# A change to a kernel

A Trainium2 kernel in raw Bass. Each change is traced through the code before it is run; then its result is given, and at the end why.

## The inputs

From the reference program:

~~~python
D_MODEL = 2048
BATCH = 1
SEQ = 256
DEPTH = 1
CHUNK = 64
N_META = 16
HEAD_DIM = 128
SB_HEADS = 8
FOX_HEADS = 8
SB_WIDTH = SB_HEADS * HEAD_DIM
FOX_WIDTH = FOX_HEADS * HEAD_DIM
MIX_WIDTH = SB_WIDTH + FOX_WIDTH
C_IN = 3 * SB_WIDTH + 4 * FOX_WIDTH + FOX_HEADS
Q_BLOCK = 128
PEER_HEADS = 8
PEER_TOPK = 16
N_KEYS = 128
N_EXPERTS = N_KEYS * N_KEYS
D_KEY = 256
PEER_BLOCK = 128
EPS = 1e-6
N_ATTN_HEADS = 8
ATTN_WIDTH = N_ATTN_HEADS * HEAD_DIM
MOBA_BLOCK = 256
MOBA_TOPK = 3
Q_CHUNK = 32
ROPE_THETA = 10000.0
SSM_WIDTH = D_MODEL // 2
SSM_GROUP = 16
SSM_GROUPS = SSM_WIDTH // SSM_GROUP
SSM_STATE = 64
FFN_HIDDEN = 5632
CONV_WIDTH = 3
N_BRANCHES = 2
N_MOD = 6
IN_WIDTH = 3 * ATTN_WIDTH + SSM_WIDTH + N_BRANCHES * D_MODEL
NEG_INF = -1e30
_drawn_inputs = setup_inputs
def setup_inputs(seed=0):
    out = dict(first_inputs(seed))
    for name, value in second_inputs(seed + 1).items():
        if name != "x":
            out[name + "_2"] = value
    return out
def setup_inputs(seed=0):
    import zlib
    import numpy as np
    out = dict(_drawn_inputs(seed))
    spreads = {}
    factors = {'fox_q_gain': 4.75,
     'fox_k_gain': 5.353,
     'sb_out_gain': 2.991,
     'fox_out_gain': 4.491,
     'norm_ffn': 2.714,
     'b_mod_2': 7.94,
     'norm1_g_2': 8.0,
     'q_norm_g_2': 8.0,
     'k_norm_g_2': 8.0,
     'ssm_lambda_re_2': 64.0,
     'ssm_lambda_im_2': 64.0,
     'ssm_log_dt_2': 64.0,
     'ssm_b_re_2': 64.0,
     'ssm_b_im_2': 64.0,
     'ssm_c_re_2': 64.0,
     'ssm_c_im_2': 64.0,
     'w_glu_2': 3.336,
     'b_glu_2': 196.793,
     'norm2_g_2': 8.0,
     'conv_b_2': 33.473}
    for name, (base, spread) in spreads.items():
        noise = np.random.default_rng([zlib.crc32(name.encode()), seed]).standard_normal(out[name].shape)
        drawn = base * np.exp(spread * noise) if base else spread * noise
        out[name] = __import__('jax').numpy.asarray(drawn.astype(out[name].dtype))
    for name, factor in factors.items():
        out[name] = (out[name] * factor).astype(out[name].dtype)
    return out
~~~

## The kernel

This version passes the check below. Parts that the changes do not touch are left out, as marked.

~~~python
from contextlib import ExitStack, contextmanager
import numpy as np
import concourse.bass as bass
from concourse import mybir
F32 = mybir.dt.float32
F32R = mybir.dt.float32r
I32 = mybir.dt.int32
U32 = mybir.dt.uint32
ALU = mybir.AluOpType
ACT = mybir.ActivationFunctionType
AX = mybir.AxisListType
P = 128
SEQ = 256
META = 16
KEYS = META + SEQ
D = 2048
KC = D // P
HEADS = 8
RING = 4
HALF = 1024
PAIRS = 2
# ... lines 22 to 27 stand in the diff
FC = FFN // P
N_MOD = 6
MOD_FIRST = 3
MOD_RING = 4
MOD_LATE_RING = 2
NEG = -1e30
# ... lines 34 to 38 left out
STREAM = [("w_in", 112), ("w_out", 32), ("w_query", 32), ("peer_u", 256), ("peer_v", 256), ("w_in_2", 128),
          ("w_glu", 8), ("w_attn_br", 16), ("w_ssm_br", 16), ("w_out_2", 32), ("w_up", 176), ("w_down", 88)]
FIRST = {}
_n = 0
for _name, _halves in STREAM:
    FIRST[_name] = _n
# ... lines 45 to 47 left out
class Steps:
    def __init__(self, eng, sem):
        self.eng, self.sem, self.done, self.turn = eng, sem, 0, 0
    def link(self, ins):
        ins.then_inc(self.sem, 1)
        self.done += 1
        self.eng.wait_ge(self.sem, self.turn + self.done)
    @contextmanager
    def loop(self, turns, links):
        with self.eng.Fori(0, turns) as i:
            before, self.turn = self.done, i * links
            yield i
            assert self.done - before == links, (self.done - before, links)
            self.turn = 0
            self.done = before + links * turns
def quarter(q):
    return slice(q * HALF // 2, (q + 1) * HALF // 2)
def build(nc, d, out):
    ctx = ExitStack()
    with ctx:
        def sb(name, shape, dt=F32):
            return ctx.enter_context(nc.sbuf_tensor(name, shape, dt))
        def sem(name):
            return ctx.enter_context(nc.semaphore(name))
        at = -(-nc.sbuf_base // 32) * 32
        arena = sb("arena", [P, 2 * KC * KEYS])
        hhi = nc.alloc_sbuf_tensor_at("hhi", [P, KC, KEYS], F32R, offset=at)
        hlo = nc.alloc_sbuf_tensor_at("hlo", [P, KC, KEYS], F32R, offset=at + KC * KEYS * 4)
        raw = sb("raw", [P, RING, HALF])
        whi = sb("whi", [P, PAIRS, HALF], F32R)
        wlo = sb("wlo", [P, PAIRS, HALF], F32R)
# ... lines 79 to 85 stand in the diff
        vecs = sb("vecs", [P, 240])
        mod = sb("mod", [P, N_MOD * KC])
        gmod = sb("gmod", [P, KC])
        rstd = sb("rstd", [P, 2, KEYS])
        small = sb("small", [P, 44])
        late = sb("late", [P, 768])
        picked = late[:, :].rearrange("p (a b) -> p a b", a=3)
        convw = late[:, 0:352].rearrange("p (a b) -> p a b", a=4)
        posi = late[:, 352:608].bitcast(I32)
        lamp = late[:, 608:768].rearrange("p (a b) -> p a b", a=5)
# ... lines 96 to 102 stand in the diff
            for s in shape:
                n *= s
            assert start + n <= 128 * SEQ
            v = big[:, start:start + n]
            if len(shape) == 1:
# ... lines 108 to 127 left out
        sumf = big[0:HEADS, B1 + 32 * KEYS:B1 + 33 * KEYS]
        pickh = big[0:HEADS, B1 + 33 * KEYS:B1 + 41 * KEYS].rearrange("p (a b) -> p a b", a=HEADS)
        negf = big[0:HEADS, B1 + 41 * KEYS:B1 + 49 * KEYS].rearrange("p (a b) -> p a b", a=HEADS)
        logf = big[0:HEADS, B1 + 49 * KEYS:B1 + 50 * KEYS]
        logt = big[0:HEADS, B1 + 50 * KEYS:B1 + 51 * KEYS]
        def attention_parts(of, at):
            parts, out = [("q", 256), ("k", 384), ("v", 384), ("vn", 384), ("a", 768), ("e", 768), ("L", 768),
                          ("w", 768), ("P", 2 * KEYS), ("PT", 768)], {}
            for n, size in parts:
                out[n] = of[:, at:at + size]
                at += size
            return out
        a1 = [attention_parts(big, B1), attention_parts(arena, 0)]
        sums_of = [small[:, 0:8], small[:, 36:44]]
        ga = region(0, N_SUB, SEQ)
        TAIL = 88
        qx = region(TAIL * SEQ, 16, SEQ)
        sx = region((TAIL + 16) * SEQ, 2, 16, N_SUB)
        T0 = (TAIL + 32) * SEQ
        st = region(T0, 256)
        st2 = region(T0 + 256, 256)
        cand = region(T0 + 512, 256)
        oneh = region(T0 + 768, 16, 16)
# ... lines 151 to 159 stand in the diff
        rs2 = arena[:, 16 * SEQ:32 * SEQ].rearrange("p (a b) -> p a b", a=16)
        cosr = region(B2 + 8192, SEQ)
        sinr = region(B2 + 8448, SEQ)
        angr = region(B2 + 8704, SEQ)
# ... lines 164 to 176 left out
        s5_ang, s5_num = (wide_tile(arena[:, 1024 * k:1024 * (k + 1)]) for k in (0, 1))
        s5_sin = [wide_tile(arena[:, 1024 * k:1024 * (k + 1)]) for k in (2, 3)]
        s5_out = [wide_tile(arena[:, 1024 * k:1024 * (k + 1)]) for k in (4, 5, 6, 7)]
# ... lines 180 to 187 left out
        keysx = region((TAIL - 8) * SEQ, D)
# ... lines 189 to 191 left out
        quarters_used = sem("quarters_used")
# ... lines 193 to 195 left out
        banks_free = sem("banks_free")
# ... lines 197 to 222 left out
        sb_staged, sb_z, sb_soft, sb_v, sb_log, sb_after, sb_logw, sb_expw, sb_w, sb_out = (
            sem("sb_" + n) for n in "staged z soft v log after logw expw w out".split())
        sb_free, fa_free, ma_free = (sem(n + "_free") for n in ("sb", "fa", "ma"))
        fa_staged, fa_scores, fa_v, fa_max, fa_exp, fa_p, fa_pt, fa_ptc, fa_out = (
            sem("fa_" + n) for n in "staged scores v max exp p pt ptc out".split())
        ma_staged, ma_scores, ma_v, ma_max, ma_exp, ma_p, ma_pt, ma_ptc, ma_out = (
            sem("ma_" + n) for n in "staged scores v max exp p pt ptc out".split())
        msq, msum, mvar, mrstd, merged_ready = (sem("m_" + n) for n in "sq sum var rstd ready".split())
        x1_ready = sem("x1_ready")
        keys_in = sem("keys_in")
        sx_done = sem("sx_done")
# ... lines 234 to 240 stand in the diff
        lam_in, lam_a, lam_b, lam_c, lam_d = (sem("l_" + n) for n in "in a b c d".split())
        bc_in = [sem(f"s5_bcin{s}") for s in range(2)]
        s5_z, s5_xp = sem("s5_z"), sem("s5_xp")
        bc_used, s5_lam, s5_raw, s5_u, s5_bu, s5_angr, s5_sinr, s5_x, s5_y, s5_ys, s5_gel = (
            sem("s5_" + n) for n in "bcused lam raw u bu ang sin x y ys gelu".split())
# ... lines 246 to 249 left out
        up_pre, up_silu, act_ready = (sem("up_" + n) for n in "pre silu ready".split())
# ... lines 251 to 255 left out
        def _(sp):
            sp.dma_start(x0[:, :, :], d["x"]).then_inc(x_in, 16)
            sp.dma_start(vecs[:, :], d["vecs"]).then_inc(vecs_in, 16)
            sp.dma_start(wf[:, :, :], d["w_f"]).then_inc(vecs_in, 16)
            for name, halves in STREAM:
                with sp.Fori(0, halves // RING) as g:
# ... lines 262 to 268 left out
        def _(pool):
            s = Steps(pool, pool_steps)
            s.link(pool.memset(ident[:, :], 0.0))
            s.link(pool.memset(later[:, :], 1.0))
            s.link(pool.memset(swap[:, :], 0.0))
            s.link(pool.memset(causal[:, :, :], 0.0))
            s.link(pool.memset(seen[:, :, :], 1.0))
            s.link(pool.affine_select(out=ident[:, :], in_=ident[:, :], compare_op=ALU.not_equal, fill=1.0,
                                      base=0, pattern=[[-1, P]], channel_multiplier=1))
            s.link(pool.affine_select(out=later[:, :], in_=later[:, :], compare_op=ALU.is_gt, fill=0.0,
                                      base=0, pattern=[[-1, P]], channel_multiplier=1))
            for shift in (64, -64):
                s.link(pool.affine_select(out=swap[:, :], in_=swap[:, :], compare_op=ALU.not_equal, fill=1.0,
                                          base=shift, pattern=[[-1, P]], channel_multiplier=1))
            s.link(pool.affine_select(out=causal[:, :, :], in_=causal[:, :, :], compare_op=ALU.is_ge, fill=NEG,
                                      base=META, pattern=[[P, 2], [-1, KEYS]], channel_multiplier=1))
            s.link(pool.affine_select(out=seen[:, :, :], in_=seen[:, :, :], compare_op=ALU.is_gt, fill=0.0,
                                      base=META, pattern=[[-P, 3], [1, SEQ]], channel_multiplier=-1))
            pool.iota(ramp[:, :], pattern=[[1, SEQ]], base=0, channel_multiplier=0,
                      allow_small_or_imprecise_dtypes=True).then_inc(consts_ready, 1)
            with pool.Fori(0, MOD_FIRST) as part:
                for kc in range(KC):
                    pool.wait_ge(modw_used, part * KC + kc + 1)
                    pool.dma_start(modring[:, kc % MOD_RING, :],
                                   d["w_mod"][part * KC + kc]).then_inc(modw_in[kc % MOD_RING], 16)
            pool.wait_ge(mod_summed, 1)
            s.link(pool.memset(pickh[:, :, :], 0.0))
# ... lines 296 to 307 stand in the diff
                    pool.wait_ge(modw_used, part * KC + (kc + MOD_RING - MOD_LATE_RING + 1))
                    pool.dma_start(modlring[:, kc % MOD_LATE_RING, :],
                                   d["w_mod"][part * KC + kc]).then_inc(modl_in[kc % MOD_LATE_RING], 16)
            pool.wait_ge(ma_out, HEADS)
# ... lines 312 to 318 left out
            with pool.Fori(0, 3) as g:
# ... lines 320 to 327 left out
        def _(pe):
            def sum_features(of, n, bank, width, at, sem_in, value, sem_out):
                pe.wait_ge(sem_in, value)
                for c in range(n):
                    last = pe.matmul(PS[:, bank, at:at + width], ones[:, :], of[:, c, :], start=c == 0, stop=c == n - 1)
                last.then_inc(sem_out, 1)
            def three(out, hi, lo, rhi, rlo, start, stop, **more):
                pe.matmul(out, hi, rhi, start=start, stop=False, **more)
# ... lines 336 to 345 stand in the diff
                            for kc in range(8):
                                if kc % 4 == 0:
                                    pe.wait_ge(lo_ready, g * 16 + 2 * (RING + h0_ + 2 * c + half) + kc // 4 + 1)
                                at_ = slice(kc * P, (kc + 1) * P)
                                last = three(PS[:, c, 0:width], whi[:, half, at_], wlo[:, half, at_],
                                             hhi[:, half * 8 + kc, o:], hlo[:, half * 8 + kc, o:],
# ... lines 352 to 357 stand in the diff
                    for c in range(8):
                        pe.wait_ge(banks_free, g * 8 + (chunk0 + c + 1))
                        for kc in range(8):
                            if kc % 4 == 0:
                                pe.wait_ge(lo_ready, g * 16 + 2 * (RING + h0_ + c) + kc // 4 + 1)
                            at_ = slice(kc * P, (kc + 1) * P)
                            last = three(PS[:, c % 4, 0:SEQ], whi[:, c % 2, at_], wlo[:, c % 2, at_],
                                         hhi[:, base + kc, META:], hlo[:, base + kc, META:], kc == 0, kc == 7)
                            if kc % 4 == 3:
                                last.then_inc(quarters_used, 1)
            def spread(name, turns, first, staged):
                h0_ = FIRST[name]
                def body(g, opening):
                    for b in range(4):
                        pe.wait_ge(stage_lo, g * 4 + (staged + b + 1))
                        for half in range(2):
                            for m in range(8):
# ... lines 375 to 378 left out
                                last = three(PS[:, mm // 2, (mm % 2) * SEQ:(mm % 2 + 1) * SEQ], whi[:, half, at_],
                                             wlo[:, half, at_], hhi[:, b % 2, META:], hlo[:, b % 2, META:],
                                             opening and b == 0 and mm % 2 == 0, False, skip_group_check=True)
                                if m % 4 == 3:
                                    last.then_inc(quarters_used, 1)
                if first:
                    body(0, True)
                with pe.Fori(1 if first else 0, turns) as g:
                    body(g, False)
            def spread_tokens(name, turns, staged):
                h0_ = FIRST[name]
                def body(g, opening):
                    for b in range(4):
                        opens = opening and b == 0
                        pe.wait_ge(stage_lo, g * 4 + (staged + b + 1))
                        for half in range(2):
                            for q in range(2):
                                pe.wait_ge(lo_ready, g * 16 + 2 * (RING + h0_ + 2 * b + half) + q + 1)
                                for t in range(2):
                                    o_ = slice(META + t * P, META + (t + 1) * P)
                                    bank = PS[:, t * 4 + half * 2 + q, :]
# ... lines 400 to 403 left out
                                last.then_inc(quarters_used, 1)
# ... lines 405 to 407 left out
            def softmax_heads(a, keys, kbase, src, staged, scores, v_ready, p_ready, pt, ptc, done, decays):
                nk = -(-keys // P)
                width = [min(P, keys - P * j) for j in range(nk)]
# ... lines 411 to 438 left out
                def sums_of_values(g):
                    for b in range(2):
# ... lines 441 to 446 left out
                        last.then_inc(done, 1)
# ... lines 448 to 468 left out
            pe.wait_ge(banks_free, 4 + 56)
# ... lines 470 to 507 left out
            with pe.Fori(0, HEADS // 2 - 1) as g:
# ... lines 509 to 511 left out
            sb_later(HEADS // 2 - 1)
            sb_sums(HEADS // 2 - 1)
            pe.wait_ge(stage_zero, 1)
            softmax_heads(a1, KEYS, 32, p1, fa_staged, fa_scores, fa_v, fa_p, fa_pt, fa_ptc, fa_out, True)
            for part in range(2):
                pe.wait_ge(msq, 2)
                for c in range(8):
                    last = pe.matmul(PS[:, 7, part * SEQ:(part + 1) * SEQ], ones[:, :],
                                     sq1[:, part * 8 + c, 0:SEQ], start=c == 0, stop=c == 7)
                last.then_inc(msum, 1)
            pe.wait_ge(in_ready, SPLITS["merged"])
            dense("w_out", 56, SEQ)
            sum_features(sq0[:, :, META:], KC, 7, SEQ, 0, squares, 2, sums)
            pe.wait_ge(in_ready, SPLITS["h2"])
            dense("w_query", 72, SEQ)
            pe.wait_ge(banks_free, 4 + 88)
            pe.wait_ge(keys_in, 16)
            for n in range(8):
                t, q4 = n // 4, n % 4
                for k in range(4):
                    hp = q4 * 4 + k
                    last = pe.matmul(PS[:, n, k * P:(k + 1) * P], qx[:, hp, t * P:(t + 1) * P],
# ... lines 534 to 553 stand in the diff
            for c in range(KC):
                for t in range(2):
                    last = pe.transpose(PS[:, c // 2, (c % 2) * SEQ + t * P:(c % 2) * SEQ + (t + 1) * P],
                                        acc_t[:, t, c * P:(c + 1) * P], ident[:, :])
                if c % 2 == 1:
# ... lines 559 to 562 left out
            dense("w_in_2", 216, SEQ)
            pe.wait_ge(head_sq, 2)
            pe.wait_ge(banks_free, 4 + 280)
# ... lines 566 to 572 left out
            with pe.Fori(0, 8) as g:
# ... lines 574 to 577 left out
            def project(g, c):
                pe.wait_ge(bc_in[c % 2], (g + c // 2) * 32 + 32)
                pe.wait_ge(s5_u, g * 2 + (c + 1))
                for q in range(4):
                    for part in range(2):
                        last = pe.matmul(PS[:, q, part * SEQ:(part + 1) * SEQ],
                                         bst[32 * q:32 * q + 32, c % 2, part, :], ust[32 * q:32 * q + 32, :],
# ... lines 585 to 606 left out
            pe.wait_ge(banks_free, 4 + 288)
# ... lines 608 to 618 left out
        def _(sc):
            s = Steps(sc, act_steps)
            f = sc.activation
            def split(g, first, n):
                for k in range(2):
                    m = first + n + k
                    sc.wait_ge(raw_in[m % RING], g * 32 + 16 * (m // RING + 1))
                    for q in range(2):
                        sc.wait_ge(quarters_used, g * 16 + (2 * m + q + 1))
                        f(whi[:, m % PAIRS, quarter(q)], raw[:, m % RING, quarter(q)], ACT.Copy).then_inc(hi_ready, 1)
            def copy_out(name, chunk0, tiles, at, dst, func, width):
                with sc.Fori(0, tiles // 4) as g:
                    for k in range(4):
                        split(g, FIRST[name] + 2 * at, 2 * k + 2)
                        sc.wait_ge(quarters_used, g * 16 + 2 * (PAIRS + FIRST[name] + 2 * (at + k + 1)))
                        f(dst(g * 4 + (at + k)), PS[:, k, 0:width], func).then_inc(banks_free, 1)
# ... lines 635 to 643 left out
            def spread_in(name, turns, of, staged, last):
                def body(g, end):
                    for k in range(4):
                        if not (end and k == 3):
                            sc.wait_ge(quarters_used, g * 16 + 2 * (PAIRS + FIRST[name] + 2 * k))
                            f(hhi[:, (k + 1) % 2, META:], of(g * 4 + (k + 1)), ACT.Copy).then_inc(stage_hi, 1)
                        if not (end and last and k == 3):
                            split(g, FIRST[name], 2 * k + 2)
                f(hhi[:, 0, META:], of(0), ACT.Copy).then_inc(stage_hi, 1)
# ... lines 653 to 655 left out
            def root(n):
                sc.wait_ge(var_ready, n)
                f(rstd[:, 0, :], rstd[:, 0, :], ACT.Sqrt).then_inc(rstd_ready, 1)
# ... lines 659 to 682 left out
            f(small[:, 8:24], vecs[:, V_C:V_C + KC], ACT.Silu).then_inc(c_ready, 1)
            f(sq0[:, :, :], x0[:, :, :], ACT.Square).then_inc(squares, 1)
            root(1)
            for m in range(2):
                sc.wait_ge(raw_in[m], 16)
                sc.wait_ge(quarters_used, 2 * m + 2)
# ... lines 689 to 692 left out
            sc.wait_ge(banks_free, 4 + 56)
# ... lines 694 to 700 left out
            f(logt, logt, ACT.Ln, bias=1.0).then_inc(flog_ln, 1)
            with s.loop(HEADS // 2, 4) as g:
                for b in range(2):
# ... lines 704 to 707 left out
                    f(a1[b]["e"], a1[b]["e"], ACT.Ln, bias=1.0).then_inc(sb_soft, 1)
# ... lines 709 to 717 left out
            f(sq1[:, 0:8, 0:SEQ], p1[:, 0:8, META:], ACT.Square).then_inc(msq, 1)
            f(sq1[:, 8:16, 0:SEQ], p1[:, 24:32, META:], ACT.Square).then_inc(msq, 1)
# ... lines 720 to 722 left out
            f(rstd[:, :, 0:SEQ], rstd[:, :, 0:SEQ], ACT.Sqrt).then_inc(mrstd, 1)
            split_input(SPLITS["h"], hm, 0, 4, META)
            split_only("w_out", 16)
            sc.wait_ge(banks_free, 4 + 72)
            f(sq0[:, :, META:], xT[:, :, META:], ACT.Square).then_inc(squares, 1)
            sc.dma_start(d["x1"], xT[:, :, META:]).then_inc(x1_saved, 16)
            root(2)
            split_input(SPLITS["merged"], hm, 0, 4, META)
# ... lines 731 to 736 left out
            def gelus(g, start, k):
                split(g, FIRST["peer_u"] + 2 * start, 2 * k + 2)
                sc.wait_ge(quarters_used, g * 16 + 2 * (PAIRS + FIRST["peer_u"] + 2 * (start + k + 1)))
                f(ga[:, g * 4 + (start + k), :], PS[:, k, 0:SEQ], ACT.Gelu).then_inc(banks_free, 1)
            def gelu_out(start, turns):
                with sc.Fori(0, turns) as g:
                    for k in range(4):
                        gelus(g, start, k)
            with sc.Fori(0, 16) as u:
                gelus(u, 0, 0)
                gelus(u, 0, 1)
                gelus(u, 0, 2)
# ... lines 749 to 757 stand in the diff
                sc.wait_ge(quarters_used, 2 * (PAIRS + FIRST["w_in_2"]) - 3 + q)
                f(acc_t[:, 0, q * 512:(q + 1) * 512], PS[:, q, :], ACT.Copy).then_inc(acc_copied, 1)
            sc.wait_ge(quarters_used, 2 * (PAIRS + FIRST["w_in_2"]))
            sc.dma_start(x2[:, :, :], d["x1"]).then_inc(x1_back, 16)
# ... lines 762 to 768 left out
            split_input(SPLITS["h2"], h2b, 0, 4, META)
            copy_out("w_in_2", 216, 32, 0, lambda c: p2[:, c, :], ACT.Copy, SEQ)
            copy_out("w_in_2", 216, 32, 32, lambda c: p2[:, c, :], ACT.Sigmoid, SEQ)
            sc.wait_ge(banks_free, 4 + 280)
# ... lines 773 to 777 left out
            s.link(f(cosr, angr, ACT.Sin, scale=0.5))
# ... lines 779 to 785 left out
            f(sq2[:, 13, 0:32], lamp[:, 4, :], ACT.Sin, scale=0.5).then_inc(lam_c, 1)
            sc.wait_ge(s5_lam, 1)
            def angles(g, c):
                for q in range(4):
                    f(s5_num[:, q, :], ramp[:, :], ACT.Copy, scale=lamp[:, 2, bass.ds(g * 8 + (c * 4 + q), 1)])
                for q in range(4):
                    last = f(s5_ang[:, q, :], ramp[:, :], ACT.Copy,
                             scale=lamp[:, 4, bass.ds(g * 8 + (c * 4 + q), 1)])
# ... lines 794 to 800 left out
                f(s5_cos[c % 2], s5_cos[c % 2], ACT.Copy, scale=-2.0, bias=1.0).then_inc(s5_sinr, 1)
            def gelu(g, c):
# ... lines 803 to 814 left out
            for k in range(8):
                if k % 2 == 0:
                    split(0, FIRST["w_glu"], k + 2)
                sc.wait_ge(quarters_used, 2 * (PAIRS + FIRST["w_glu"] + k + 1))
                f(glug[:, k, :], PS[:, k % 4, 0:SEQ], ACT.Sigmoid,
                  bias=vecs[:, V_BGLU + k:V_BGLU + k + 1]).then_inc(banks_free, 1)
# ... lines 821 to 825 left out
            sc.wait_ge(banks_free, 4 + 336)
# ... lines 827 to 829 left out
            with sc.Fori(0, 22) as g:
                for k in range(4):
                    split(g, FIRST["w_up"], 2 * k + 2)
                    sc.wait_ge(quarters_used, g * 16 + 2 * (PAIRS + FIRST["w_up"] + 2 * (k + 1)))
                    sc.wait_ge(act_ready, g * 2 + k // 2 + 1)
                    f(cva if k % 2 == 0 else cgt, PS[:, k, 0:SEQ], ACT.Identity,
                      scale=convw[:, 2, bass.ds(g * 4 + k, 1)], bias=convw[:, 3, bass.ds(g * 4 + k, 1)]).then_inc(up_pre, 1)
                    if k % 2 == 1:
                        sc.wait_ge(banks_free, g * 4 + (4 + 336 + k + 1))
# ... lines 839 to 842 left out
        def _(dv):
# ... lines 844 to 849 left out
            def split(g, first, n):
                for k in range(2):
                    m = first + n + k
                    for q in range(2):
                        dv.wait_ge(hi_ready, g * 16 + (2 * m + q + 1))
                        dv.tensor_tensor(wlo[:, m % PAIRS, quarter(q)], raw[:, m % RING, quarter(q)],
                                         whi[:, m % PAIRS, quarter(q)], ALU.subtract).then_inc(lo_ready, 1)
# ... lines 857 to 866 left out
            def spread_in(name, turns, of, staged, last):
# ... lines 868 to 876 left out
                dv.tensor_tensor(hlo[:, 0, META:], of(0), hhi[:, 0, META:], ALU.subtract).then_inc(stage_lo, 1)
# ... lines 878 to 880 left out
            def normalise(turn, width, x, h, group0, gain, shift=None):
# ... lines 882 to 884 left out
                dv.reciprocal(rstd[:, 0, 0:width], rstd[:, 1, 0:width]).then_inc(var_ready, 1)
# ... lines 886 to 890 left out
                for c in range(KC):
# ... lines 892 to 896 left out
                    if c % 4 == 3:
                        dv.memset(small[:, 26:27], 0.0).then_inc(in_f32, 1)
                        dv.wait_ge(in_f32, group0 + c // 4 + 1)
                split_input(group0, h, 0, 4, o)
            def head_norms(turn, sq, rs, src, base, width, gains):
                for n in range(16):
                    dv.wait_ge(head_sum, turn * 16 + n + 1)
                    dv.tensor_scalar(rs[:, n, :], PS[:, n % 4, 0:width], 1.0 / P, EPS, ALU.mult, ALU.add).then_inc(head_var, 1)
# ... lines 905 to 913 left out
            def softmax_heads(a, keys, src, qbase, vbase, o, staged, scores, mx, ex, p_ready, done, free):
# ... lines 915 to 921 left out
                def heads(g, last):
# ... lines 923 to 934 left out
                    for b in range(2):
                        dv.wait_ge(done, g * 2 + (b + 1))
# ... lines 937 to 941 left out
                dv.wait_ge(free, HEADS + 2)
# ... lines 943 to 949 left out
            dv.memset(small[:, 26:27], 0.0).then_inc(lo_ready, 2 * RING)
            dv.memset(gmod[:, 15:16], 0.0).then_inc(quarters_used, 2 * PAIRS)
            dv.memset(small[:, 27:28], 0.0).then_inc(banks_free, 4)
            dv.memset(small[:, 28:29], 0.0).then_inc(modw_used, MOD_RING)
            for n, one in enumerate((s5_gel, sb_free, sb_free, fa_free, fa_free, ma_free, ma_free, rot_done, act_ready)):
                dv.memset(gmod[:, n:n + 1], 0.0).then_inc(one, 1)
            dv.memset(small[:, 29:30], 0.0).then_inc(consts_ready, 1)
# ... lines 957 to 962 left out
            done = 0
            with dv.Fori(0, MOD_FIRST) as part:
                for kc in range(KC):
                    split(part * 4, 0, 2 * kc + 2)
                    dv.wait_ge(modw_in[kc % MOD_RING], part * (KC // MOD_RING * 16) + (kc // MOD_RING + 1) * 16)
                    dv.wait_ge(modw_used, part * KC + (kc + MOD_RING))
# ... lines 969 to 982 left out
            dv.tensor_scalar(logf, PS[0:HEADS, 5, 0:KEYS], vecs[0:HEADS, V_BF:V_BF + 1], None, ALU.add).then_inc(flog_in, 1)
# ... lines 984 to 993 left out
            def sb_stage(g, ahead):
                for b in range(2):
                    n = 2 * ahead + b
                    dv.tensor_scalar(a1[b]["q"], p1[:, g * 2 + n, META:], SCALE, None, ALU.mult).then_inc(sb_staged, 1)
                    move(a1[b]["k"][:, 0:KEYS], p1[:, g * 2 + (n + 8), :]).then_inc(sb_staged, 1)
                    move(a1[b]["v"][:, 0:KEYS], p1[:, g * 2 + (n + 16), :]).then_inc(sb_staged, 1)
            def sb_heads(g, last):
# ... lines 1001 to 1009 left out
                for b in range(2):
                    after = PS[:, 3 * b:3 * b + 2, :].rearrange("p a b -> p (a b)")[:, 0:768]
# ... lines 1012 to 1019 left out
                for b in range(2):
                    dv.wait_ge(sb_out, g * 2 + (b + 1))
                    move(p1[:, g * 2 + b, META:], PS[:, 6 + b, 0:SEQ]).then_inc(sb_free, 1)
# ... lines 1023 to 1026 left out
            dv.wait_ge(sb_free, HEADS + 2)
            softmax_heads(a1, KEYS, p1, 24, 40, META, fa_staged, fa_scores, fa_max, fa_exp, fa_p, fa_out, fa_free)
            dv.memset(small[:, 26:27], 0.0).then_inc(fa_staged, 1)
# ... lines 1030 to 1032 left out
            dv.reciprocal(rstd[:, :, 0:SEQ], rs1[:, 0:2, 0:SEQ]).then_inc(mvar, 1)
# ... lines 1034 to 1040 left out
            dv.memset(small[:, 26:27], 0.0).then_inc(in_f32, 4)
            split_input(SPLITS["h"], hm, 0, 4, META)
            dv.wait_ge(x0_again, 16)
            with dv.Fori(0, 4) as g:
                for k in range(4):
                    split(g, FIRST["w_out"], 2 * k + 2)
                    dv.wait_ge(quarters_used, g * 16 + 2 * (PAIRS + FIRST["w_out"] + 2 * (k + 1)))
                    dv.tensor_tensor(xT[:, g * 4 + k, META:], xT[:, g * 4 + k, META:], PS[:, k, 0:SEQ],
                                     ALU.add).then_inc(banks_free, 1)
            dv.wait_ge(banks_free, 4 + 72)
# ... lines 1051 to 1054 left out
            with s.loop(16, 28) as u:
# ... lines 1056 to 1058 left out
                for side, v in ((0, v1), (1, v2)):
# ... lines 1060 to 1064 left out
                    dv.max_index(idx[:, side, 0:8], v[:, 0:8], a)
# ... lines 1066 to 1069 left out
                    link(dv.max_index(idx[:, side, 8:16], v[:, 8:16], b))
                link(dv.tensor_copy(small_t[:, 3:5, :], idx[:, 0:2, :]))
                split(u, FIRST["peer_u"], 4)
                c3 = cand.rearrange("p (a b) -> p a b", a=16)
                link(dv.tensor_tensor(c3, v1.unsqueeze(2).to_broadcast([P, 16, 16]),
                                      v2.unsqueeze(1).to_broadcast([P, 16, 16]), ALU.add))
                hold()
                link(dv.max(vb[:, 0:8], cand))
                link(dv.tensor_scalar(small[:, 6:7], vb[:, 0:1], -1.0, None, ALU.mult))
# ... lines 1079 to 1084 left out
                dv.memset(small[:, 26:27], 0.0).then_inc(best_ready, 1)
                link(dv.max_index(idx[:, 2, 8:16], vb[:, 8:16], st2))
                split(u, FIRST["peer_u"], 6)
# ... lines 1088 to 1090 left out
                for side in range(2):
                    link(dv.tensor_tensor(oneh, ramp[:, 0:16].unsqueeze(1).to_broadcast([P, 16, 16]),
                                          small_t[:, 5 + side, :].unsqueeze(2).to_broadcast([P, 16, 16]), ALU.is_equal))
                    link(dv.tensor_tensor(oneh, oneh, small_t[:, 3 + side, :].unsqueeze(1).to_broadcast([P, 16, 16]),
                                          ALU.mult))
                    link(dv.tensor_reduce(small_t[:, 7 + side, :], oneh, AX.X, ALU.add))
                split(u, FIRST["peer_u"], 8)
                dv.wait_ge(best_exp, u + 1)
                link(dv.reciprocal(small[:, 27:28], small[:, 7:8]))
# ... lines 1100 to 1139 stand in the diff
                dv.wait_ge(quarters_used, 2 * (PAIRS + FIRST["w_in_2"]) - 3 + q)
                move(acc_t[:, 1, q * 512:(q + 1) * 512], PS[:, 4 + q, :]).then_inc(acc_copied, 1)
            dv.wait_ge(x1_back, 16)
            dv.wait_ge(acc_turned, 8)
            link(dv.tensor_tensor(x2[:, :, :], x2[:, :, :], PS[:, :, :].rearrange("p a (b t) -> p (a b) t", b=2), ALU.add))
            dv.memset(small[:, 26:27], 0.0).then_inc(experts_done, 1)
            dv.memset(small[:, 27:28], 0.0).then_inc(x2_ready, 1)
            link(dv.scalar_tensor_tensor(gmod[:, :], mod[:, 16:32], 1.0, vecs[:, V_N1:V_N1 + KC], ALU.add, ALU.mult))
            normalise(3, SEQ, x2, h2b, SPLITS["h2"], lambda c: gmod[:, c:c + 1], lambda c: mod[:, c:c + 1])
            with dv.Fori(0, N_MOD - MOD_FIRST) as part:
                for kc in range(KC):
                    split(part * 5, FIRST["w_in_2"], 2 * (kc + (kc + 3) // 4) + 2)
                    dv.wait_ge(modl_in[kc % MOD_LATE_RING],
                               part * (KC // MOD_LATE_RING * 16) + (kc // MOD_LATE_RING + 1) * 16)
                    dv.wait_ge(modw_used, part * KC + (MOD_FIRST * KC + kc + MOD_RING))
                    if kc == 0:
                        i = dv.tensor_scalar(modlate[:, part, :], modlring[:, 0, :], small[:, 8:9], None, ALU.mult)
                    else:
                        i = dv.scalar_tensor_tensor(modlate[:, part, :], modlring[:, kc % MOD_LATE_RING, :],
                                                    small[:, 8 + kc:9 + kc], modlate[:, part, :], ALU.mult, ALU.add)
                    i.then_inc(modw_used, 1)
                    if kc % 4 == 0:
                        split(part * 5, FIRST["w_in_2"], 2 * (kc + (kc + 3) // 4 + 1) + 2)
            split(15, FIRST["w_in_2"], 2)
            split(15, FIRST["w_in_2"], 4)
            split(15, FIRST["w_in_2"], 6)
            split(15, FIRST["w_in_2"], 8)
# ... lines 1167 to 1178 left out
            with s.loop(8, 4) as g:
                for b in range(2):
                    dv.wait_ge(swapped, g * 2 + b + 1)
                    link(dv.tensor_tensor(numr, PS[:, b, 0:SEQ], sinr, ALU.mult))
# ... lines 1183 to 1188 stand in the diff
            sn, sh = sq2[:, 12, 0:32], sq2[:, 13, 0:32]
            cre, cim = small2[:, 0, :], small2[:, 1, :]
            dv.wait_ge(lam_a, 1)
            link(dv.tensor_tensor(mag, lr, dt, ALU.mult))
# ... lines 1193 to 1214 left out
            dv.memset(small[:, 26:27], 0.0).then_inc(s5_lam, 1)
            wide = lambda v, g, c: v[:, bass.ds(g * 8 + c * 4, 4)].unsqueeze(2).to_broadcast([P, 4, 32])
            bre = PS[:, 0:4, 0:SEQ]
            bim = PS[:, 0:4, SEQ:]
            def output(g, c):
                dv.wait_ge(s5_y, g * 2 + (c + 1))
                dv.wait_ge(s5_gel, g * 2 + c + 1)
                link(dv.scalar_tensor_tensor(ysum, p2[:, g * 2 + (c + 24), :], vecs[:, bass.ds(g * 2 + (c + V_D), 1)],
                                             PS[:, 4, 0:SEQ], ALU.mult, ALU.add))
                dv.memset(small[:, 27:28], 0.0).then_inc(s5_ys, 1)
            def chunk(g, c, first=False, last=False):
# ... lines 1226 to 1248 left out
                dv.memset(small[:, 28:29], 0.0).then_inc(s5_z, 1)
# ... lines 1250 to 1271 left out
            dv.memset(small[:, 26:27], 0.0).then_inc(in_f32, 2)
# ... lines 1273 to 1276 left out
            with dv.Fori(0, 2) as g:
                for k in range(8):
                    if k % 2 == 0:
                        split(g, FIRST["w_attn_br"], k + 2)
                    dv.wait_ge(quarters_used, g * 16 + 2 * (PAIRS + FIRST["w_attn_br"] + k + 1))
                    dv.tensor_tensor(h2b[:, g * 8 + k, :], PS[:, k % 4, 0:SEQ], p2[:, g * 8 + (32 + k), :],
                                     ALU.mult).then_inc(banks_free, 1)
            dv.wait_ge(banks_free, 4 + 304)
            link(dv.tensor_tensor(p2[:, 24:32, :], p2[:, 24:32, :], glug[:, :, :], ALU.mult))
            dv.memset(small[:, 27:28], 0.0).then_inc(in_f32, 1)
            split_input(SPLITS["ya"], p2[:, 24:32, :], 0, 8, META)
            with s.loop(2, 8) as g:
                for k in range(8):
                    if k % 2 == 0:
                        split(g, FIRST["w_ssm_br"], k + 2)
                    dv.wait_ge(quarters_used, g * 16 + 2 * (PAIRS + FIRST["w_ssm_br"] + k + 1))
                    dv.tensor_tensor(mtmp[:, k % 2, :], PS[:, k % 4, 0:SEQ], p2[:, g * 8 + (48 + k), :],
                                     ALU.mult).then_inc(banks_free, 1)
                    dv.wait_ge(banks_free, g * 8 + (4 + 304 + k + 1))
                    link(dv.tensor_tensor(h2b[:, g * 8 + k, :], h2b[:, g * 8 + k, :], mtmp[:, k % 2, :], ALU.add))
            dv.memset(small[:, 26:27], 0.0).then_inc(in_f32, 2)
            split_input(SPLITS["ys"], h2b, 0, 8, META)
            with dv.Fori(0, 4) as g:
                for k in range(4):
                    split(g, FIRST["w_out_2"], 2 * k + 2)
                    dv.wait_ge(quarters_used, g * 16 + 2 * (PAIRS + FIRST["w_out_2"] + 2 * (k + 1)))
                    dv.scalar_tensor_tensor(x2[:, g * 4 + k, :], PS[:, k, 0:SEQ], mod[:, bass.ds(g * 4 + (32 + k), 1)],
                                            x2[:, g * 4 + k, :], ALU.mult, ALU.add).then_inc(banks_free, 1)
            dv.wait_ge(banks_free, 4 + 336)
            link(dv.scalar_tensor_tensor(gmod[:, :], mod[:, 64:80], 1.0, vecs[:, V_N2:V_N2 + KC], ALU.add, ALU.mult))
            normalise(4, SEQ, x2, h2b, SPLITS["m2"], lambda c: gmod[:, c:c + 1], lambda c: mod[:, 48 + c:49 + c])
            with s.loop(22, 4) as g:
                for k in range(4):
# ... lines 1310 to 1314 left out
                    dv.scalar_tensor_tensor(dst[:, 2:], PS[:, k, 0:SEQ - 2], convw[:, 0, bass.ds(g * 4 + k, 1)],
                                            dst[:, 2:], ALU.mult, ALU.add).then_inc(banks_free, 1)
                    if k % 2 == 1:
                        dv.wait_ge(banks_free, g * 4 + (4 + 336 + k + 1))
# ... lines 1319 to 1321 left out
            dv.wait_ge(quarters_used, 2 * (PAIRS + TOTAL))
# ... lines 1323 to 1325 left out
            dv.memset(small[:, 26:27], 0.0).then_inc(y_ready, 16)
INPUTS = ("x", "vecs", "convw", "w_f", "keys", "pos", "lam", "s5_b", "s5_c", "w_mod") + tuple(n for n, _ in STREAM)
def kernel(x, meta_tokens, norm_mix, w_in, b_forget, fox_q_gain, fox_k_gain, sb_out_gain, fox_out_gain, w_out,
# ... lines 1329 to 1342 left out
    rows = np.concatenate([np.asarray(meta_tokens), np.asarray(x)[0]], axis=0)
# ... lines 1344 to 1379 left out
    for part, (b, c) in enumerate(((ssm_b_re_2, ssm_c_re_2), (ssm_b_im_2, ssm_c_im_2))):
# ... lines 1381 to 1398 left out
~~~

## The check

Each version is built for the chip and then run in the instruction-level simulator with its race detector on. The run must end, and the outputs must be finite and agree with the reference within bounds. A version can fail by a data race, a semaphore race, a deadlock, NaN or inf, wrong values, a read of memory that it has not written, or a refusal by the build. The simulator fills memory that was never written with NaN and refuses most reads of bytes that still belong to an earlier tile.

## Change 1, to the kernel above

~~~diff
--- before.py
+++ after.py
@@ -22,6 +22,8 @@
 SCALE = float(P) ** -0.5
 EPS = 1e-6
 TOPK = 16
+GATED = 68
+BESIDE = 128 - GATED
 N_SUB = 128
 SLOTS = HEADS * TOPK
 FFN = 5632
@@ -79,7 +81,9 @@
         big = sb("big", [P, 128 * SEQ])
         ident = sb("ident", [P, P])
         ones = sb("ones", [P, P])
-        later = sb("later", [P, P])
+        scrap = sb("scrap", [P, SEQ])
+        later = scrap[:, 0:P]
+        wf = scrap[:, P:].rearrange("p (a b) -> p a b", a=KC)
         swap = sb("swap", [P, P])
         ramp = sb("ramp", [P, SEQ])
         causal = sb("causal", [P, 2, KEYS])
@@ -96,7 +100,6 @@
         small_t = sb("small_t", [P, 10, 16])
         small2 = sb("small2", [P, 2, 32])
         idx = sb("idx", [P, 3, 16], U32)
-        wf = sb("wf", [P, KC, HEADS])
         PS = ctx.enter_context(nc.psum_tensor("PS", [P, 8, 512], F32))
         def region(start, *shape):
             n = 1
@@ -151,9 +154,10 @@
         sel = region(T0 + 1024, 3, 2, SLOTS)
         sel8 = region(T0 + 1024, 3, 2 * HEADS, TOPK)
         best = region(T0 + 1024 + 768, 16)
-        hTf = arena
-        oneA = hTf[:, 0:2048].rearrange("p (g t i) -> p g t i", g=4, t=4)
-        oneB = hTf[:, 2048:4096].rearrange("p (g t i) -> p g t i", g=4, t=4)
+        rows_one = rstd[:, :, :].rearrange("p a b -> p (a b)")[:, 0:512].rearrange("p (t i) -> p t i", t=4)
+        cols_one = causal[:, :, :].rearrange("p a b -> p (a b)")[:, 0:512].rearrange("p (t i) -> p t i", t=4)
+        rows_end = arena[:, 1088:3136].rearrange("p (b t i) -> p b t i", b=4, t=4)
+        cols_end = arena[:, 5440:7488].rearrange("p (b t i) -> p b t i", b=4, t=4)
         p2 = region(0, 64, SEQ)
         B2 = 64 * SEQ
         sq2 = arena[:, 0:16 * SEQ].rearrange("p (a b) -> p a b", a=16)
@@ -234,7 +238,9 @@
         sx_copied = sem("sx_copied")
         best_ready, best_exp, picks_done, picks_turned, picks_ready = (
             sem("pk_" + n) for n in "best exp done turned ready".split())
-        hots, weighted, gates_done, gates_used = (sem("g_" + n) for n in "hots weighted done used".split())
+        cols_hot, rows_hot, gates_done, gates_used, gelu_used = (
+            sem("g_" + n) for n in "cols rows done used gelu".split())
+        causal_again = sem("causal_again")
         experts_done = sem("experts_done")
         x2_ready = sem("x2_ready")
         ang_ready, sin_ready, rot_sq, swapped, rot_done = (sem("r_" + n) for n in "ang sin sq swapped done".split())
@@ -296,12 +302,10 @@
             pool.affine_select(out=pickh[:, :, :], in_=pickh[:, :, :], compare_op=ALU.not_equal, fill=1.0,
                                base=0, pattern=[[-1, HEADS], [0, KEYS]],
                                channel_multiplier=1).then_inc(stage_zero, 1)
-            with pool.Fori(0, SEQ // 16) as g:
-                for b in range(4):
-                    pool.wait_ge(hots, g * 8 + b * 2 + 2)
-                    pool.tensor_tensor(oneA[:, b, :, :], oneA[:, b, :, :],
-                                       picked[:, 2, bass.ds(g * 16 + b * 4, 4)].unsqueeze(2).to_broadcast([P, 4, P]),
-                                       ALU.mult).then_inc(weighted, 1)
+            pool.wait_ge(gates_done, BESIDE)
+            s.link(pool.memset(causal[:, :, :], 0.0))
+            pool.affine_select(out=causal[:, :, :], in_=causal[:, :, :], compare_op=ALU.is_ge, fill=NEG,
+                               base=META, pattern=[[P, 2], [-1, KEYS]], channel_multiplier=1).then_inc(causal_again, 1)
             pool.wait_ge(in_ready, SPLITS["h3"])
             with pool.Fori(MOD_FIRST, N_MOD) as part:
                 for kc in range(KC):
@@ -336,10 +340,13 @@
                 pe.matmul(out, hi, rlo, start=False, stop=False, **more)
                 return pe.matmul(out, lo, rhi, start=False, stop=stop, **more)
             def dense(name, chunk0, width, turns=None):
+                n = dict(STREAM)[name] // 8
+                with pe.Fori(*(turns or (0, n))) as g:
+                    dense_turn(name, chunk0, width, g)
+            def dense_turn(name, chunk0, width, g, after=None):
                 h0_ = FIRST[name]
                 o = KEYS - width
-                n = dict(STREAM)[name] // 8
-                with pe.Fori(*(turns or (0, n))) as g:
+                if True:
                     for c in range(4):
                         pe.wait_ge(banks_free, g * 4 + (chunk0 + c + 1))
                         for half in range(2):
@@ -352,6 +359,8 @@
                                              half == 0 and kc == 0, half == 1 and kc == 7)
                                 if kc % 4 == 3:
                                     last.then_inc(quarters_used, 1)
+                        if after is not None:
+                            after(c)
             def dense_half(name, chunk0, base):
                 h0_ = FIRST[name]
                 with pe.Fori(0, dict(STREAM)[name] // 8) as g:
@@ -534,20 +543,27 @@
                                      keysx[:, hp * P:(hp + 1) * P], start=True, stop=True)
                 last.then_inc(sx_done, 1)
             pe.wait_ge(sx_copied, 8)
-            dense("peer_u", 88, SEQ, (0, TAIL // 4))
+            dense("peer_u", 88, SEQ, (0, GATED // 4))
             pe.wait_ge(picks_done, 48)
             for n in range(6):
                 pe.transpose(PS[:, 4 + n // 4, (n % 4) * P:(n % 4 + 1) * P], sel[:, n % 3, n // 3, :],
                              ident[:, :]).then_inc(picks_turned, 1)
-            dense("peer_u", 88, SEQ, (TAIL // 4, N_SUB // 4))
-            with pe.Fori(0, SEQ // 16) as g:
-                for b in range(4):
-                    pe.wait_ge(weighted, g * 4 + b + 1)
-                    pe.wait_ge(gates_used, g * 4 + b + 1)
-                    for k in range(4):
-                        last = pe.matmul(PS[:, b, k * P:(k + 1) * P], oneA[:, b, k, :], oneB[:, b, k, :],
-                                         start=True, stop=True)
-                    last.then_inc(gates_done, 1)
+            def gate_sums(bank, rows, cols):
+                for k in range(4):
+                    last = pe.matmul(PS[:, bank, k * P:(k + 1) * P], rows[:, k, :], cols[:, k, :], start=True, stop=True)
+                last.then_inc(gates_done, 1)
+            with pe.Fori(GATED // 4, N_SUB // 4) as g:
+                def gates_beside(k):
+                    pe.wait_ge(rows_hot, g * 4 + (k + 1 - GATED))
+                    pe.wait_ge(cols_hot, g * 4 + (k + 1 - GATED))
+                    pe.wait_ge(gates_used, g * 4 + (k + 1 - GATED))
+                    gate_sums(4 + k, rows_one, cols_one)
+                dense_turn("peer_u", 88, SEQ, g, gates_beside)
+            for k in range(4):
+                pe.wait_ge(rows_hot, BESIDE + min(k + 1, 2))
+                pe.wait_ge(cols_hot, BESIDE + k + 1)
+                pe.wait_ge(gates_used, BESIDE + k + 1)
+                gate_sums(4 + k, rows_end[:, k, :, :], cols_end[:, k, :, :])
             pe.wait_ge(gates_used, 4 + SEQ // 4)
             spread_tokens("peer_v", N_SUB // 4, 0)
             pe.wait_ge(acc_copied, 8)
@@ -749,9 +765,30 @@
                 sc.wait_ge(best_ready, u + 1)
                 f(best, best, ACT.Exp, bias=small[:, 6:7], accum_out=small[:, 7:8]).then_inc(best_exp, 1)
                 gelus(u, 0, 3)
-            gelu_out(64, (TAIL - 64) // 4)
+            gelu_out(64, (GATED - 64) // 4)
             sc.wait_ge(picks_ready, 6)
-            gelu_out(TAIL, (N_SUB - TAIL) // 4)
+            for c in range(GATED, N_SUB):
+                b = c - GATED
+                if b > 0:
+                    sc.wait_ge(gates_done, b)
+                for k in range(4):
+                    i = f(rows_one[:, k, :], ramp[:, 0:P], ACT.Abs, scale=-1.0, bias=picked[:, 0, 4 * b + k:4 * b + k + 1])
+                s.link(i)
+                f(rows_one, rows_one, ACT.Relu, scale=-1.0, bias=1.0).then_inc(rows_hot, 1)
+                split(0, FIRST["peer_u"], 2 * c + 2)
+                sc.wait_ge(quarters_used, 2 * (PAIRS + FIRST["peer_u"] + 2 * (c + 1)))
+                if b > 0:
+                    if b > 1:
+                        sc.wait_ge(gelu_used, b - 1)
+                    f(scrap[:, 0:4 * b], PS[:, c % 4, 0:4 * b], ACT.Gelu)
+                f(ga[:, c, 4 * b:], PS[:, c % 4, 4 * b:SEQ], ACT.Gelu).then_inc(banks_free, 1)
+            sc.wait_ge(quarters_used, 2 * (PAIRS + FIRST["peer_v"]))
+            for k in range(2):
+                for t in range(4):
+                    token = 4 * (BESIDE + k) + t
+                    i = f(rows_end[:, k, t, :], ramp[:, 0:P], ACT.Abs, scale=-1.0, bias=picked[:, 0, token:token + 1])
+                s.link(i)
+                f(rows_end[:, k, :, :], rows_end[:, k, :, :], ACT.Relu, scale=-1.0, bias=1.0).then_inc(rows_hot, 1)
             sc.wait_ge(gates_used, 4 + SEQ // 4)
             spread_in("peer_v", N_SUB // 4, lambda j: ga[:, j, :], 0, False)
             for q in range(4):
@@ -1100,40 +1137,56 @@
                 link(dv.tensor_scalar(small_t[:, 9, :], best, small[:, 27:28], None, ALU.mult))
                 for c in range(3):
                     move(sel8[:, c, u, :], small_t[:, 7 + c, :]).then_inc(picks_done, 1)
-            with dv.Fori(16, TAIL // 4) as g:
+            with dv.Fori(16, GATED // 4) as g:
                 for k in range(4):
                     split(g, FIRST["peer_u"], 2 * k + 2)
+            dv.memset(small[:, 26:27], 0.0).then_inc(gates_used, 4)
             dv.wait_ge(picks_turned, 6)
             for n in range(6):
                 dv.tensor_copy(picked[:, n % 3, (n // 3) * P:(n // 3 + 1) * P],
                                PS[:, 4 + n // 4, (n % 4) * P:(n % 4 + 1) * P]).then_inc(picks_ready, 1)
-            with dv.Fori(TAIL // 4, N_SUB // 4) as g:
+            dv.wait_ge(picks_ready, 6)
+            def hot_cols(b, to):
                 for k in range(4):
-                    split(g, FIRST["peer_u"], 2 * k + 2)
-            dv.wait_ge(picks_ready, 6)
+                    t = 4 * b + k
+                    i = dv.tensor_scalar(to[:, k, :], ramp[:, 0:P], picked[:, 1, t:t + 1], picked[:, 2, t:t + 1],
+                                         ALU.is_equal, ALU.mult)
+                return i
+            def apply_gates(b, made):
+                dv.wait_ge(gates_done, b + 1)
+                of = PS[:, 4 + b % 4, :].rearrange("p (t j) -> p j t", t=4)
+                i = dv.tensor_tensor(ga[:, 0:made, 4 * b:4 * b + 4], ga[:, 0:made, 4 * b:4 * b + 4], of[:, 0:made, :], ALU.mult)
+                if made < N_SUB:
+                    i = dv.tensor_copy(ga[:, made:, 4 * b:4 * b + 4], of[:, made:, :])
+                i.then_inc(gates_used, 1)
+            def gate_late(c):
+                n = 4 * (c - GATED)
+                dv.tensor_tensor(ga[:, c, 0:n], ga[:, c, 0:n], scrap[:, 0:n], ALU.mult).then_inc(gelu_used, 1)
+            for c in range(GATED, N_SUB):
+                b = c - GATED
+                if b > 0:
+                    dv.wait_ge(gates_done, b)
+                hot_cols(b, cols_one).then_inc(cols_hot, 1)
+                if b > 0:
+                    dv.wait_ge(banks_free, 4 + 88 + c)
+                    if b > 1:
+                        gate_late(c - 1)
+                    apply_gates(b - 1, c)
+                split(0, FIRST["peer_u"], 2 * c + 2)
+            dv.wait_ge(quarters_used, 2 * (PAIRS + FIRST["peer_v"]))
+            for k in range(4):
+                i = hot_cols(BESIDE + k, cols_end[:, k, :, :])
+                if k >= 2:
+                    for t in range(4):
+                        token = 4 * (BESIDE + k) + t
+                        i = dv.tensor_scalar(rows_end[:, k, t, :], ramp[:, 0:P], picked[:, 0, token:token + 1], None, ALU.is_equal)
+                i.then_inc(cols_hot, 1)
             dv.wait_ge(banks_free, 4 + 216)
-            dv.wait_ge(quarters_used, 2 * (PAIRS + FIRST["peer_v"]))
-            dv.memset(small[:, 26:27], 0.0).then_inc(gates_used, 4)
-            def one_hots(g, b):
-                for side, one in ((1, oneB), (0, oneA)):
-                    dv.tensor_tensor(one[:, b % 4, :, :], ramp[:, 0:P].unsqueeze(1).to_broadcast([P, 4, P]),
-                                     picked[:, side, bass.ds(g * 16 + b * 4, 4)].unsqueeze(2).to_broadcast([P, 4, P]),
-                                     ALU.is_equal).then_inc(hots, 1)
-            def apply_gates(g, b):
-                dv.wait_ge(gates_done, g * 4 + b + 1)
-                part = ga[:, :, bass.ds(g * 16 + b * 4, 4)]
-                dv.tensor_tensor(part, part, PS[:, b, :].rearrange("p (t j) -> p j t", t=4),
-                                 ALU.mult).then_inc(gates_used, 1)
-            one_hots(0, 0)
-            one_hots(0, 1)
-            with dv.Fori(0, SEQ // 16 - 1) as g:
-                for b in range(4):
-                    one_hots(g, b + 2)
-                    apply_gates(g, b)
-            for b in range(4):
-                if b < 2:
-                    one_hots(SEQ // 16 - 1, b + 2)
-                apply_gates(SEQ // 16 - 1, b)
+            gate_late(N_SUB - 1)
+            apply_gates(BESIDE - 1, N_SUB)
+            dv.wait_ge(gelu_used, BESIDE - 1)
+            for k in range(4):
+                apply_gates(BESIDE + k, N_SUB)
             dv.wait_ge(gates_used, 4 + SEQ // 4)
             spread_in("peer_v", N_SUB // 4, lambda j: ga[:, j, :], 0, False)
             for q in range(4):
@@ -1183,6 +1236,7 @@
                     link(dv.tensor_tensor(p2[:, g * 2 + b, :], p2[:, g * 2 + b, :], cosr, ALU.mult))
                     dv.tensor_tensor(p2[:, g * 2 + b, :], p2[:, g * 2 + b, :], numr, ALU.add).then_inc(rot_done, 1)
                     dv.wait_ge(rot_done, g * 2 + b + 2)
+            dv.wait_ge(causal_again, 1)
             softmax_heads(a2, SEQ, p2, 0, 16, 0, ma_staged, ma_scores, ma_max, ma_exp, ma_p, ma_out, ma_free)
             lr, li, dt, mag, phi = (lamp[:, k, :] for k in range(5))
             t = [sq2[:, 8 + k, 0:32] for k in range(4)]
~~~

### Trace

1. The diff, hunk by hunk.
- Constants GATED = 68, BESIDE = 60.
- `later` and `wf` become the halves of one `scrap` [P, 256]; the old `wf` tensor goes.
- `rows_one` lies on rstd (512 of 544 columns), `cols_one` on causal (512 of 544), and `rows_end` and `cols_end` on arena 1088:3136 and 5440:7488. oneA and oneB go.
- Semaphores cols_hot, rows_hot, gelu_used and causal_again appear; hots and weighted go.
- Pool: the weighting loop goes, and causal is rebuilt after gates_done 60.
- PE: `dense` is factored into `dense_turn` with a hook. Gate sums go to banks 4..7 beside chunks 68..127, and four more follow.
- ACT: builds row one-hots and splits each chunk's gelu between scrap and ga.
- DVE: builds column one-hots, and adds apply_gates(b, made) and gate_late.
- DVE waits causal_again before the last attention.

2. Sizes. `scrap[:, P:]` has 128 columns = KC * HEADS = 16 * 8. The largest gelu in scrap is 4 * 59 = 236 columns, within 256. The space change is a saving. `later` and `wf` serve the first block's attention and forget gate in the printed lines, long before chunk 69 first writes scrap. Some of their reads are left out.

3. Arena overlap. hhi is arena 0:4352 and hlo 4352:8704. Do the end one-hots hit live operands? ACT and DVE both wait `quarters_used, 2 * (PAIRS + FIRST["peer_v"])`, so every peer_u matmul is done. Stages 0 and 1 of spread_in use 0:544 and 4352:4896, below 1088 and 5440. Closed.

4. PE trips. Chunk 68 is g=17, k=0, with waits of 1 on rows_hot, cols_hot and gates_used, bank 4. The initial 4 in gates_used now comes before the picked copies out of banks 4 and 5. Can gate 0 overwrite them? rows_hot 1 follows ACT's `wait_ge(picks_ready, 6)`, so no. Gate 4 (bank 4 again) needs gates_used 5, which is apply 0. At the end, gate 60 needs gates_used 61, or 57 applies, the last being apply 56, the previous user of bank 4. Total 4 + 64 = 68 = `4 + SEQ // 4`. Closed.

5. Weight splits. Chunk c's turn splits halves 2c+2 and 2c+3; chunk 67 split 136 and 137 for chunk 68, and chunk 127 splits 256 and 257, the first of peer_v. With g=0, m is absolute, and raw_in waits 16*(m//4+1), which equals the looped formula.

6. Deadlock? DVE turn c waits gates_done b (PE, after chunk c-1) and banks_free 92+c (gelu of c-1). ACT's gelu c-1 needs PE chunk c-1 and gelu_used b-2, which is gate_late(c-2), issued in DVE turn c-1. PE chunk c needs the split of DVE turn c-1. PE gate b needs the one-hots made at the head of turn c on both engines, before anything that depends on gate b. Every edge goes backward; no cycle. The tail is similar: rows_hot reaches 62, matching `BESIDE + min(k + 1, 2)`, and cols_hot reaches 64.

7. Values. Relu(1 - |picked0 - ramp|) is an exact one-hot for integers. The weight moves from rows to columns, leaving the product unchanged. For chunk c, blocks 0..b-1 get raw gates by the copies with made <= c, and scrap holds the gelu of tokens 0:4b. The rest is gelu in ga, multiplied by later applies. Chunk 69: apply(0, 69) copies its gate for tokens 0:4, gelu writes ga from token 4, and gate_late(69) multiplies 0:4. Correct if executed in order.

8. Overlay on big. Copies reach chunks up to 127, over sel, sx and qx. Their readers ended before picks_turned 6, which DVE has waited for. Closed.

9. Restored state. Pool rebuilds causal after gates_done 60, when PE has read the last cols_one, and DVE waits causal_again before using it. rstd is next written by normalise(3), after all gates. Closed.

10. scrap reuse. ACT at b=2 waits gelu_used 1 before overwriting scrap, and gate_late(69) supplies it. The unsemaphored scrap gelu precedes the ga gelu that increments banks_free; the Trainium skill's ScalarE queue is strict FIFO, so its increment stands for both. Closed.

11. The gate_late read-after-write on DVE. In turn c=69, `dv.tensor_copy(ga[:, made:, 4 * b:4 * b + 4], of[:, made:, :])` with b=0, made=69 writes ga[:, 69, 0:4] and increments gates_used to 5. In turn c=70, gate_late(69) reads and writes ga[:, 69, 0:4]. Which wait seen by DVE implies that the copy completed?
- `dv.wait_ge(gates_done, 2)`: PE's gate 1 needs gates_used 2, already met by the initial 4; it also needs cols_hot 2, from the head of turn 69, before the copy.
- `dv.wait_ge(banks_free, 92 + 70)`: gelu of chunk 69 comes after its matmuls, which use the split of turn 68, also before the copy.
- The split of turn 69 waits hi_ready, from ACT's split, which depends on chunk 69's matmuls. Its own lo_ready increments follow the copy, but feed chunk 70, which nothing before gate_late(69) awaits.
No wait covers the copy.

12. Middle and last trips. At c=100 (b=32), gate_late(99) reads blocks 0..30. Block 30 was copied in turn 99. Block 29 is covered, since gate_late(98) came after its copy, ACT saw it through gelu_used 30, and DVE sees gelu 99. Block 30 is not. At the end, gate_late(127) reads block 58, copied in turn 127. The waits on banks_free 220 and quarters_used reach chunk 127, fed by the split of turn 126, and gate_late(126), issued before that copy. Again open.

13. Does queue order close it? The Trainium skill's VectorE page says the DRAIN does not make a same-engine read-after-write safe and that a semaphore is what orders it. It also reports that one intervening DVE op removed the stale read on silicon; here four split subtractions and four column one-hots intervene. So stale data on a chip is unlikely, yet no semaphore orders the pair. Surrounding code places `link` or a self-wait on such pairs, for example `dv.wait_ge(rot_done, g * 2 + b + 2)` and the modw_used wait between modlate accumulations. A detector that works by semaphores would report the access at chunk 70.

14. Remaining DVE pairs. apply_gates(b-1, c) touches block b-1 only, written in chunks below c by ACT and covered by banks_free. The PSUM banks read by ACT (c % 4) and DVE (4 + b % 4) differ. No other fault appears.

15. Weighing. Counts, values, overlays and progress hold. The one open dependency is the gate copy into ga[:, c-1, ...] followed by gate_late(c-1) on the same engine, met first at c=70 and present on every schedule. The forecast is a data race report; the remaining doubt is whether intervening DVE instructions satisfy the detector.

Verdict before the run: it fails with a data race (chance of passing: 36 in 100).

### Result

The version failed with a data race.

~~~text
RaceCondition: Single-core race (core 0)
READ(big) without proper synchronization with prior op WRITE(big) which is DVE instruction #1712, but this READ is only synchronized with DVE instructions through #1710.
Prior Instruction I-10601 : DVE TensorCopy out=[dt.float32@big_set+17664:[[32768, 128], [256, 59], [1, 4]]] in=[dt.float32@PS_set+2117:[[4096, 128], [1, 59], [128, 4]]]  update:S[g_used]++1
Current Instruction I-10616 : DVE TensorTensor wait:S[banks_free]>=162 out=[dt.float32@big_set+17664:[[32768, 128], [1, 4]]] in=[dt.float32@big_set+17664:[[32768, 128], [1, 4]], dt.float32@scrap_set:[[256, 128], [1, 4]]] op=AluOpType.mult  update:S[g_gelu]++1
~~~

## Trying a fix

Steps 11 and 12 found it. I-10601 is apply_gates(0, 69) copying into ga[:, 69:, 0:4]; I-10616 is gate_late(69), whose wait banks_free>=162 reaches DVE only through #1710, not #1712. The multiply needs gates_used 5; chunk 127 needs 63.

~~~diff
--- before.py
+++ after.py
@@ -1162,4 +1162,5 @@
             def gate_late(c):
                 n = 4 * (c - GATED)
+                dv.wait_ge(gates_used, 4 + c - GATED)
                 dv.tensor_tensor(ga[:, c, 0:n], ga[:, c, 0:n], scrap[:, 0:n], ALU.mult).then_inc(gelu_used, 1)
             for c in range(GATED, N_SUB):
~~~

gate_late(c) reads blocks 0 to c - 69, so it needs the first 4 plus c - 68 applies: 5 at chunk 69, 63 at chunk 127. Each apply was issued earlier on DVE, so the wait cannot deadlock, and no increment escapes its count. Both calls pass through the one line. The later applies touch other tokens. A fault in the overlays on scrap, rstd or causal, whose left-out users are unseen, could still show. Chance of passing: 84 in 100.

The patched version passed the check.

The pass confirms that with this wait the simulator finds no unordered pair, and that the wait blocks nothing; a chip run was not made. One attribution above needs correction: the reach to #1710, the last column one-hot of turn 69, comes from `dv.wait_ge(gates_done, b)` at 2, since PE's gate 1 waits for `cols_hot` 2. The wait for `banks_free` 162 alone reaches back only to earlier DVE work, the split of turn 68. It cures the fault and adds no more order than needed, since the newest block read is the one copied last. It gives up only the freedom to start the multiply before that copy completes. The same wait could stand right after each `apply_gates(b - 1, c)`.

## Why change 1 failed

A DVE read of an earlier DVE write needs a semaphore path that the write's completion feeds, or an explicit drain between the two; the message applies this rule, and the VectorE page agrees that the DRAIN after every DVE op does not replace it. Before the change no gate was copied into `ga`: each apply multiplied its own tokens once, and `gates_used` was awaited before DVE read the products.

On a chip this pair is likely harmless (not run). The page measured that one intervening DVE op removes the stale read, and four split subtractions plus four one-hots stand between. That is a measurement, not a guarantee.

The trace in hindsight. The forecast of a data race was right, and steps 11 and 12 decided it. Step 15 left open whether the intervening DVE instructions, eight by step 13's count, satisfy the detector; the message settles that they do not. Steps 6 and 14, on progress and the other pairs, fit the pass of the patched version, as far as the simulator goes. Steps 2 and 9 rested partly on left-out lines about earlier readers and later writers. One sentence of step 2 needs correction: the space change is not a saving, since `later` (128 columns) and `wf` (16 * 8 = 128) took the same 256 columns that `scrap` takes, and the new one-hots lie on existing tensors. It did not affect the verdict.

To carry over. When a change lets one DVE instruction write part of a buffer and a later DVE instruction read it back, find a semaphore value that the reader waits for and that cannot be reached until the writer has completed. The increment may be the writer's own or that of a later DVE instruction, as step 12 shows for block 29. A wait on another engine counts only if that engine's increment depends on the writer's completion.
